# Sharing out the one-hot building for the dense expert gates among Vector, Scalar and GpSimd

A Trainium2 kernel in raw Bass, reviewed for correctness before it was run.

## The reference

~~~python
import jax, jax.numpy as jnp
from jax import lax
import numpy as np
D_MODEL = 1024
BATCH = 1
SEQ = 128
DEPTH = 2
DEC_BATCH = 1
DEC_SEQ = 512
PAST_LEN = 128
GRID_W = 64
CHUNK = 128
D_MIX = D_MODEL
D_GMLP = D_MIX // 2
D_MLSTM = D_MIX - D_GMLP
H_GMLP = 4
H_MLSTM = 4
DH = D_MLSTM // H_MLSTM
CONV_K = 3
N_KEYS = 128
N_EXPERTS = N_KEYS * N_KEYS
PEER_HEADS = 8
PEER_TOPK = 16
D_KEY = 256
D_HALF = D_KEY // 2
N_GATES = 4 * H_MLSTM
D_IN = 2 * D_GMLP + 4 * D_MLSTM + N_GATES
SPLITS = [D_GMLP, 2 * D_GMLP, 2 * D_GMLP + 2 * D_MLSTM, 2 * D_GMLP + 3 * D_MLSTM, 2 * D_GMLP + 4 * D_MLSTM]
EPS = 1e-6
kernel_name = 'hybrid_gmlp_mlstm_peer_diffusion_step'
def rmsnorm(x, w=None):
    xf = x.astype(jnp.float32)
    y = xf * lax.rsqrt(jnp.mean(xf * xf, axis=-1, keepdims=True) + EPS)
    if w is not None:
        y = y * w.astype(jnp.float32)
    return y.astype(x.dtype)
def modulation(cond, w_mod, b_mod):
    m = jax.nn.silu(cond) @ w_mod + b_mod
    return jnp.split(m[:, None, :], 6, axis=-1)
def conv_ctx(x, w):
    S = x.shape[1]
    xp = jnp.pad(x, ((0, 0), (1, 1), (0, 0)))
    return sum(xp[:, j:j + S] * w[1, j] for j in range(CONV_K))
def conv_grid(x, w):
    B, S, C = x.shape
    rows = S // GRID_W
    xp = jnp.pad(x.reshape(B, rows, GRID_W, C), ((0, 0), (1, 1), (1, 1), (0, 0)))
    y = sum(xp[:, i:i + rows, j:j + GRID_W] * w[i, j] for i in range(CONV_K) for j in range(CONV_K))
    return y.reshape(B, S, C)
def chunk_gmlp(u, v, w_s, b_s):
    B, S, _ = u.shape
    nc = S // CHUNK
    vh = rmsnorm(v.reshape(B, S, H_GMLP, D_GMLP // H_GMLP)).reshape(B, nc, CHUNK, H_GMLP, D_GMLP // H_GMLP)
    mixed = jnp.einsum('hts,bcshd->bcthd', w_s, vh) + b_s.T[:, :, None]
    return u * mixed.reshape(B, S, D_GMLP)
def mlstm_scan(q, k, v, ig, lf, C0, n0, m0):
    B, H, S, _ = q.shape
    nc = S // CHUNK
    def to_chunks(a):
        return jnp.moveaxis(a.reshape(B, H, nc, CHUNK, *a.shape[3:]), 2, 0)
    xs = (to_chunks(q), to_chunks(k), to_chunks(v), to_chunks(ig), to_chunks(lf))
    causal = jnp.tril(jnp.ones((CHUNK, CHUNK), dtype=bool))
    def step(carry, inp):
        C, n, m = carry
        qc, kc, vc, ic, fc = inp
        b = jnp.cumsum(fc, axis=-1)
        dmat = jnp.where(causal, b[..., :, None] - b[..., None, :] + ic[..., None, :], -jnp.inf)
        prior = b + m[..., None]
        m_t = jnp.maximum(prior, jnp.max(dmat, axis=-1))
        w_intra = jnp.exp(dmat - m_t[..., None])
        w_prior = jnp.exp(prior - m_t)
        s = jnp.einsum('bhtd,bhsd->bhts', qc, kc) * w_intra
        num = w_prior[..., None] * jnp.einsum('bhtd,bhde->bhte', qc, C) + jnp.einsum('bhts,bhse->bhte', s, vc)
        den = w_prior * jnp.einsum('bhtd,bhd->bht', qc, n) + jnp.sum(s, axis=-1)
        h = num / jnp.maximum(jnp.abs(den), jnp.exp(-m_t))[..., None]
        bL = b[..., -1]
        log_end = bL[..., None] - b + ic
        m_new = jnp.maximum(bL + m, jnp.max(log_end, axis=-1))
        w_end = jnp.exp(log_end - m_new[..., None])
        decay = jnp.exp(bL + m - m_new)
        C_new = decay[..., None, None] * C + jnp.einsum('bhs,bhsd,bhse->bhde', w_end, kc, vc)
        n_new = decay[..., None] * n + jnp.einsum('bhs,bhsd->bhd', w_end, kc)
        return (C_new, n_new, m_new), h
    init = (C0.astype(jnp.float32), n0.astype(jnp.float32), m0.astype(jnp.float32))
    (C, n, m), hs = lax.scan(step, init, xs)
    return jnp.moveaxis(hs, 0, 2).reshape(B, H, S, DH), C, n, m
def token_mixers(h, conv_fn, C0, n0, m0, w_in, b_gate, conv_w, w_s, b_s, norm_w, w_out):
    B, S, _ = h.shape
    u, vs, qk, v, o, g = jnp.split(h @ w_in, SPLITS, axis=-1)
    y_a = chunk_gmlp(u, vs, w_s, b_s)
    q, k = jnp.split(jax.nn.silu(conv_fn(qk, conv_w)), 2, axis=-1)
    def heads(a):
        return a.reshape(B, S, H_MLSTM, DH).transpose(0, 2, 1, 3).astype(jnp.float32)
    q, k, v = heads(q), heads(k) * (DH ** -0.5), heads(v)
    gates = (g.reshape(B, S, 4, H_MLSTM).astype(jnp.float32) + b_gate.astype(jnp.float32)).transpose(2, 0, 3, 1)
    ig_f, lf_f = gates[0], jax.nn.log_sigmoid(gates[1])
    ig_b, lf_b = gates[2], jax.nn.log_sigmoid(gates[3])
    h_f, Cf, nf, mf = mlstm_scan(q, k, v, ig_f, lf_f, C0[:, 0], n0[:, 0], m0[:, 0])
    rev = lambda a: jnp.flip(a, axis=2)
    h_b, Cb, nb, mb = mlstm_scan(rev(q), rev(k), rev(v), rev(ig_b), rev(lf_b), C0[:, 1], n0[:, 1], m0[:, 1])
    hm = (h_f + rev(h_b)).transpose(0, 2, 1, 3)
    hm = rmsnorm(hm).reshape(B, S, D_MLSTM) * norm_w.astype(jnp.float32)
    y_b = hm.astype(h.dtype) * jax.nn.sigmoid(o)
    out = jnp.concatenate([y_a, y_b], axis=-1) @ w_out
    return out, (jnp.stack([Cf, Cb], axis=1), jnp.stack([nf, nb], axis=1), jnp.stack([mf, mb], axis=1))
def peer(h, w_pq, sub_keys, expert_u, expert_v):
    B, S, D = h.shape
    t = h.reshape(-1, D)
    T = t.shape[0]
    qh = (t @ w_pq).reshape(T, PEER_HEADS, 2, D_HALF).astype(jnp.float32)
    scores = jnp.einsum('thpd,hpkd->thpk', qh, sub_keys.astype(jnp.float32))
    s_top, i_top = lax.top_k(scores, PEER_TOPK)
    cand = s_top[:, :, 0, :, None] + s_top[:, :, 1, None, :]
    cand_idx = i_top[:, :, 0, :, None] * N_KEYS + i_top[:, :, 1, None, :]
    best, pos = lax.top_k(cand.reshape(T, PEER_HEADS, -1), PEER_TOPK)
    idx = jnp.take_along_axis(cand_idx.reshape(T, PEER_HEADS, -1), pos, axis=-1)
    gate = jax.nn.softmax(best, axis=-1).astype(h.dtype)
    def block(args):
        tb, ib, gb = args
        act = jax.nn.gelu(jnp.einsum('td,thkd->thk', tb, expert_u[ib]))
        return jnp.einsum('thk,thkd->td', gb * act, expert_v[ib])
    nb = T // CHUNK
    out = lax.map(block, (t.reshape(nb, CHUNK, D), idx.reshape(nb, CHUNK, PEER_HEADS, PEER_TOPK),
                          gate.reshape(nb, CHUNK, PEER_HEADS, PEER_TOPK)))
    return out.reshape(B, S, D)
def layer(x, mod, conv_fn, C0, n0, m0, w_in, b_gate, conv_w, w_s, b_s, norm_w, w_out,
          peer_wq, peer_keys, peer_u, peer_v):
    sh1, sc1, g1, sh2, sc2, g2 = mod
    hin = rmsnorm(x) * (1 + sc1) + sh1
    mix, state = token_mixers(hin, conv_fn, C0, n0, m0, w_in, b_gate, conv_w, w_s, b_s, norm_w, w_out)
    x = x + g1 * mix
    hin = rmsnorm(x) * (1 + sc2) + sh2
    x = x + g2 * peer(hin, peer_wq, peer_keys, peer_u, peer_v)
    return x, state
def setup_inputs(seed: int = 0) -> dict:
    key = jax.random.key(seed)
    ks = jax.random.split(key, 24)
    nrm = lambda k, shape, s: s * jax.random.normal(k, shape, jnp.float32)
    f_off = jnp.linspace(3.0, 6.0, H_MLSTM)
    z_off = jnp.zeros((H_MLSTM,), jnp.float32)
    gate_off = jnp.stack([z_off, f_off, z_off, f_off])
    return {
        'x_prompt': nrm(ks[0], (BATCH, SEQ, D_MODEL), 1.0),
        'x_sample': nrm(ks[1], (DEC_BATCH, DEC_SEQ, D_MODEL), 1.0),
        'state_C': nrm(ks[2], (DEC_BATCH, DEPTH, 2, H_MLSTM, DH, DH), DH ** -0.5),
        'state_n': nrm(ks[3], (DEC_BATCH, DEPTH, 2, H_MLSTM, DH), 1.0),
        'state_m': nrm(ks[4], (DEC_BATCH, DEPTH, 2, H_MLSTM), 0.5),
        'c': nrm(ks[5], (DEC_BATCH, D_MODEL), 1.0),
        'c_ctx': nrm(ks[6], (D_MODEL,), 1.0),
        'w_mod': nrm(ks[7], (DEPTH, D_MODEL, 6 * D_MODEL), 0.5 * D_MODEL ** -0.5),
        'b_mod': nrm(ks[8], (DEPTH, 6 * D_MODEL), 0.02),
        'w_in': nrm(ks[9], (DEPTH, D_MODEL, D_IN), D_MODEL ** -0.5),
        'b_gate': gate_off[None] + nrm(ks[10], (DEPTH, 4, H_MLSTM), 0.1),
        'conv_w': nrm(ks[11], (DEPTH, CONV_K, CONV_K, 2 * D_MLSTM), 0.3),
        'w_s': nrm(ks[12], (DEPTH, H_GMLP, CHUNK, CHUNK), CHUNK ** -0.5),
        'b_s': 1.0 + nrm(ks[13], (DEPTH, H_GMLP, CHUNK), 0.1),
        'mlstm_norm_w': 1.0 + nrm(ks[14], (DEPTH, D_MLSTM), 0.05),
        'w_out': nrm(ks[15], (DEPTH, D_MIX, D_MODEL), D_MIX ** -0.5),
        'peer_wq': nrm(ks[16], (DEPTH, D_MODEL, PEER_HEADS * D_KEY), D_MODEL ** -0.5),
        'peer_keys': nrm(ks[17], (DEPTH, PEER_HEADS, 2, N_KEYS, D_HALF), D_HALF ** -0.5),
        'peer_u': nrm(ks[18], (DEPTH, N_EXPERTS, D_MODEL), D_MODEL ** -0.5),
        'peer_v': nrm(ks[19], (DEPTH, N_EXPERTS, D_MODEL), 0.5),
        'final_norm_w': 1.0 + nrm(ks[20], (D_MODEL,), 0.05),
    }
def reference(x_prompt, x_sample, state_C, state_n, state_m, c, c_ctx, w_mod, b_mod, w_in, b_gate,
              conv_w, w_s, b_s, mlstm_norm_w, w_out, peer_wq, peer_keys, peer_u, peer_v, final_norm_w):
    B = x_prompt.shape[0]
    zC = jnp.zeros((B, 2, H_MLSTM, DH, DH), jnp.float32)
    zn = jnp.zeros((B, 2, H_MLSTM, DH), jnp.float32)
    zm = jnp.zeros((B, 2, H_MLSTM), jnp.float32)
    xp, xs = x_prompt, x_sample
    new_C, new_n, new_m = [], [], []
    for l in range(DEPTH):
        params = (w_in[l], b_gate[l], conv_w[l], w_s[l], b_s[l], mlstm_norm_w[l], w_out[l],
                  peer_wq[l], peer_keys[l], peer_u[l], peer_v[l])
        mod_ctx = modulation(c_ctx[None], w_mod[l], b_mod[l])
        mod_lat = modulation(c, w_mod[l], b_mod[l])
        xp, (Cl, nl, ml) = layer(xp, mod_ctx, conv_ctx, zC, zn, zm, *params)
        xs, _ = layer(xs, mod_lat, conv_grid, state_C[:, l], state_n[:, l], state_m[:, l], *params)
        new_C.append(Cl)
        new_n.append(nl)
        new_m.append(ml)
    y_prompt = rmsnorm(xp, final_norm_w)
    y_sample = rmsnorm(xs, final_norm_w)
    new_state_C = jnp.stack(new_C, axis=1).astype(x_prompt.dtype)
    new_state_n = jnp.stack(new_n, axis=1).astype(x_prompt.dtype)
    new_state_m = jnp.stack(new_m, axis=1).astype(x_prompt.dtype)
    return (y_prompt, y_sample, new_state_C, new_state_n, new_state_m)
_drawn_inputs = setup_inputs
def setup_inputs(seed=0):
    import zlib
    import numpy as np
    out = dict(_drawn_inputs(seed))
    spreads = {}
    factors = {'state_C': 4.438, 'state_n': 4.2, 'state_m': 6.365, 'mlstm_norm_w': 4.339}
    for name, (base, spread) in spreads.items():
        noise = np.random.default_rng([zlib.crc32(name.encode()), seed]).standard_normal(out[name].shape)
        drawn = base * np.exp(spread * noise) if base else spread * noise
        out[name] = __import__('jax').numpy.asarray(drawn.astype(out[name].dtype))
    for name, factor in factors.items():
        out[name] = (out[name] * factor).astype(out[name].dtype)
    return out
~~~

## The kernel before

This version passed the check below.

Parts that the change does not touch are left out, as marked.

~~~python
from contextlib import ExitStack
import concourse.bass as bass
from concourse import mybir
F32 = mybir.dt.float32
U32 = mybir.dt.uint32
ALU = mybir.AluOpType
ACT = mybir.ActivationFunctionType
AX = mybir.AxisListType
P = 128
D = 1024
KD = D // P
SAMPLE_TILES = 4
TILES = SAMPLE_TILES + 1
CTX = TILES - 1
T = TILES * P
NS = SAMPLE_TILES * P
DEPTH = 2
GRID_W = 64
HEADS = 4
DH = 128
R = 2 * HEADS
ROWS = 64
D_G = 512
D_IN = 2 * D_G + 4 * D_G + 4 * HEADS
N_KEYS = 128
N_EXPERTS = N_KEYS * N_KEYS
PH = 8
TOPK = 16
EPS = 1e-6
LOWEST = -3.0e38
DENSE = 3
ND = DENSE * P
GATHERED = (3, 4)
XB, XA = 32, 16
X0 = XB + XA
NX = ND - X0
PARTS, SHARES = P // XB, P // XA
MOVED = 2 * P - X0
USLOTS, VSLOTS = 8, 8
OCT = 8
BLOCKS = 6
KEPT = NX // BLOCKS
GW = NX - KEPT
BY_BLOCK = KEPT // OCT
QUAD = 4
FIRST_AT, NEXT_AT = 0, 24
SLOTS = 80
HIDDEN = TOPK - P // SHARES
BUNITS = P // PARTS // TOPK
FOLD_AT = (7, 14)
ROUNDS = (0, 1, 1 + BUNITS, 1 + BUNITS + PH, 1 + BUNITS + 2 * PH)
UNITS = ROUNDS[-1]
STEADY, BY_STEP = 18, 4
HOTS = 3
BY_SCALAR = (3, 2, 3, 2)
TURNED_AT, COPIED_AT, EXP_AT = 13, 14, 8
HEAVY = (30, 32, 34, 36)
def up_to(n, share):
    return sum(share[m % 4] for m in range(n))
def gathered_done(j):
    begun = HIDDEN + BY_STEP * max(0, min(j, STEADY) - 1)
    steps = range(STEADY, N_KEYS - 1)
    load = lambda s: 2 if s - NEXT_AT in HEAVY else 5
    return begun + (2 * UNITS * TOPK - HIDDEN - BY_STEP * (STEADY - 1)) * sum(load(s) for s in steps if s < j) // sum(load(s) for s in steps)
def rows_before(u, k):
    return u * TOPK + k - HIDDEN
def gathered_op(q):
    p, r = (q + TOPK) // (2 * TOPK), (q + TOPK) % (2 * TOPK)
    if p == 0:
        return "dot", 0, r - TOPK
    if p == UNITS:
        return "add", UNITS - 1, r
    if r == 0 or (r % 2 and r < 2 * TOPK - 1):
        return "dot", p, (r + 1) // 2
    return "add", p - 1, (r - 1) // 2
VA = DH + 1
class Lane:
    def __init__(self, eng, own):
        self.eng, self.own, self.sent, self.settled = eng, own, {}, {}
    def do(self, ins, sem=None):
        sem = self.own if sem is None else sem
        ins.then_inc(sem, 1)
        self.sent[sem.name] = (sem, self.sent.get(sem.name, (sem, 0))[1] + 1)
        return ins
    def settle(self):
        for name, (sem, n) in self.sent.items():
# ... lines 87 to 89 left out
def build(nc, io):
    ctx = ExitStack()
    cleared, made = [], {}
    def sb(name, shape, dt=F32):
        return ctx.enter_context(nc.sbuf_tensor(name, shape, dt))
    def sem(name):
        if name not in made:
            made[name] = ctx.enter_context(nc.semaphore(name))
            cleared.append(made[name])
        return made[name]
    with ctx:
# ... lines 101 to 125 left out
        spare = sb("spare", [P, 2])
        iota_k = sb("iota_k", [P, N_KEYS])
        gate_rows = nc.dram_tensor("gate_rows", (2 * DEPTH, 2 * D), F32, kind="Internal").ap()
        gate_dram = nc.dram_tensor("expert_gates", (N_KEYS // QUAD, P, QUAD * GW), F32, kind="Internal").ap()
        late_rows = nc.dram_tensor("late_rows", (2, P, D), F32, kind="Internal").ap()
        ctx_scores = nc.dram_tensor("context_scores", (P, 2 * D), F32, kind="Internal").ap()
        share_idx = nc.dram_tensor("share_experts", (XA, P), U32, kind="Internal").ap()
        share_gate = nc.dram_tensor("share_gates", (XA, P), F32, kind="Internal").ap()
        minus_m = nc.dram_tensor("minus_m_rows", (DEPTH * R, T), F32, kind="Internal").ap()
        part_rows = nc.dram_tensor("part_rows", (X0, D), F32, kind="Internal").ap()
# ... lines 136 to 138 left out
        ps = ctx.enter_context(nc.psum_tensor("ps", [P, 8, 512], F32))
# ... lines 140 to 179 left out
        gate_b = carve(kn_area, 0, 2, D)
        keys_t = carve(kn_area, 0, 2 * PH, N_KEYS)
        def rows(i):
            return gates_area[0:ROWS, i * T:(i + 1) * T]
# ... lines 184 to 189 left out
        NB_ = len(GATHERED)
# ... lines 191 to 202 left out
        eq_a = y_nat[:, 0:3, :]
        gate_s = [carve(big, 5120 + n * N_KEYS * KEPT, N_KEYS, KEPT) for n in range(2)]
        hot1 = carve(big, 21504, HOTS, OCT, P)
        hot2 = carve(big, 21504 + HOTS * OCT * P, HOTS, OCT, P)
        choice_t = carve(gates_area, 4 * T, 2, 3 * P)
        sc_b = carve(big, 27648, 2, 2 * PH, P)
        sc_4 = h_t[:, :, ND:T]
# ... lines 210 to 248 left out
        NB = DEPTH * 6
        NQ = D // 4
# ... lines 251 to 253 left out
        s_gu = [ctx.enter_context(nc.semaphore(f"u_row_{k}")) for k in range(USLOTS)]
        s_gv = [ctx.enter_context(nc.semaphore(f"v_row_{k}")) for k in range(VSLOTS)]
        TAIL = GATHERED + (2, 1, 0)
        for l in range(DEPTH):
            L = slice(l, l + 1)
# ... lines 259 to 341 left out
            JO = [0, 4, 1, 5, 2, 6, 3, 7]
            UO = (0, 3, 1, 2, CTX)
            NQK = 3 if first else 4
            U_DONE = (1, 2, 4, 6, 7)
            NPROJ = 4 * TILES
# ... lines 347 to 352 left out
            def mix_sync(sp):
# ... lines 354 to 371 left out
                sp.dma_start(bst[:, :], of("b_st", "a p h -> p (a h)")).then_inc(s_load, 16)
                sp.dma_start(normw, of("mlstm_norm_w", "a n -> a n").broadcast_to([P, D_G])).then_inc(s_load, 16)
                if first:
                    for j in range(3, 10):
# ... lines 376 to 390 left out
                sp.dma_start(gate1_b.rearrange("p c d -> p (c d)"),
                             gate_rows[2 * l:2 * l + 1].broadcast_to([P, 2 * D])).then_inc(s_grl, 16)
                sp.wait_ge(s_sc, HEADS)
                sp.wait_ge(s_kt, TILES)
# ... lines 395 to 420 left out
            def mix_tensor(pe):
# ... lines 422 to 481 left out
                pe.wait_ge(s_w[0], 16)
                for n, j in enumerate(JO):
                    if n == 1:
                        pe.wait_ge(s_gb, 3)
# ... lines 486 to 519 left out
                if first:
                    pe.wait_ge(s_gr, 2 * DEPTH)
                for q, row in enumerate((g_a, g_wp, g_em, g_we)):
                    for c in range(TILES):
                        n = (q * TILES + c) * ROWS
                        pe.transpose(ps[:, 4 + n // 512, n % 512:n % 512 + ROWS], row[:, c * P:(c + 1) * P], ident[0:ROWS, 0:ROWS])
                for r in range(R):
                    row = 32 * (r // HEADS) + r % HEADS
                    last = pe.matmul(ps[:, 7, r * TILES:(r + 1) * TILES], ident[0:ROWS, row:row + 1].broadcast_to([ROWS, P]),
                                     small[:, 2, :], start=True, stop=True)
                last.then_inc(s_ct, 1)
# ... lines 531 to 644 left out
            def mix_scalar(act):
# ... lines 646 to 709 left out
                act.dma_start(p_w.rearrange("p r t -> p (r t)"),
                              minus_m[R * l:R * (l + 1), :].rearrange("(o r) t -> o (r t)", o=1).broadcast_to([P, R * T])).then_inc(s_nm, 16)
                if first:
                    mod_rows(10)
# ... lines 714 to 798 left out
            def mix_pool(pool):
# ... lines 800 to 824 left out
                for n in range(R):
                    h, d = n // 2, n % 2
                    pool.wait_ge(s_e1, n + 1)
                    v = p_w[:, d * HEADS + h, :].rearrange("p (c t) -> p c t", t=P)
                    pool.tensor_tensor(v, v, cap[:, d:d + 1, :].broadcast_to([P, TILES, P]), ALU.add).then_inc(s_e2, 1)
                pool.wait_ge(s_pe, TILES)
                pool.wait_ge(s_cc, 1)
# ... lines 832 to 844 left out
            def mix_vector(dve):
                lane = Lane(dve, own)
                def mod_columns(j):
                    ll, m = j // 6, j % 6
                    dve.wait_ge(s_mcol, j + 1)
                    for n in range(2):
                        last = dve.scalar_tensor_tensor(
                            out=mod_t[:, ll, 8 * m:8 * m + 8, :].rearrange("p (q s) c -> p s q c", s=2)[:, n],
                            in0=ps[:, 7, n * P:(n + 1) * P].rearrange("p (q c) -> p q c", q=4)[:, :, 0:2],
                            scalar=1.0 if m in (1, 4) else 0.0,
                            in1=bmod_t[:, ll, 8 * m:8 * m + 8].rearrange("p (q s) -> p s q", s=2)[:, n].unsqueeze(2).broadcast_to([P, 4, 2]),
                            op0=ALU.add, op1=ALU.add)
                    last.then_inc(s_mod, 1)
# ... lines 858 to 959 left out
                by_c = lambda row: row.rearrange("p (c t) -> p c t", t=P)
                spread = lambda q: small[:, q, :].unsqueeze(2).broadcast_to([ROWS, TILES, P])
                lane.do(dve.tensor_scalar(g_nm, g_m, -1.0, None, ALU.mult))
                lane.do(dve.tensor_tensor(by_c(g_wp), by_c(g_m), spread(0), ALU.subtract))
# ... lines 964 to 983 left out
                for h in range(HEADS):
                    for d in range(2):
# ... lines 986 to 988 left out
                        v = p_w[:, r, :].rearrange("p (c t) -> p c t", t=P)
                        dve.tensor_tensor(v, v, cols[:, 0, :, r:r + 1].broadcast_to([P, TILES, P]), ALU.add).then_inc(s_e1, 1)
                    dve.wait_ge(s_sc, h + 1)
                    for d in range(2):
# ... lines 993 to 1005 left out
                lane.settle()
                lane.do(dve.tensor_tensor(v20, v20, rs2.unsqueeze(2).broadcast_to([P, 20, DH]), ALU.mult), s_vh)
                dve.wait_ge(s_pe, 3 * TILES)
                for h in range(HEADS):
# ... lines 1010 to 1043 left out
                def heads(t, x):
# ... lines 1045 to 1061 left out
                    lane.do(dve.tensor_tensor(h4[:, :, :, 0:DH], h4[:, :, :, 0:DH],
                                              den[:, 1, :].rearrange("p (h d) -> p h d", d=2).unsqueeze(3).broadcast_to([P, 2, 2, DH]), ALU.mult))
                    lane.settle()
                    lane.do(dve.tensor_tensor(hm[:, 2 * x * DH:(2 * x + 2) * DH].rearrange("p (h e) -> p h e", e=DH),
# ... lines 1066 to 1143 left out
            s_am = sem("scaled_one_hots")
            s_oh2 = sem("pool_one_hots")
            s_f = sem("gates_formed")
            s_fe = sem("gates_evacuated")
# ... lines 1148 to 1168 left out
            NG = len(GATHERED)
            G0 = GATHERED[0]
            SKIPPED = X0 // OCT
            GROUPS = DENSE * (P // OCT) - SKIPPED
            UNIT = [(i, t, u - ROUNDS[i]) for i, t in enumerate((CTX, G0, CTX, G0)) for u in range(ROUNDS[i], ROUNDS[i + 1])]
# ... lines 1174 to 1177 left out
            def stream(sp, j, par):
                e = bass.ds(l * N_KEYS + j, 1)
                return (lambda: sp.dma_start(u_s[par], io["peer_ut"][e].rearrange("a p (k e) -> p (a k) e", e=P)).then_inc(s_us[par], 16),
                        lambda: sp.dma_start(v_s[par], io["peer_v"].rearrange("(e p) d -> e p d", p=P)[e].rearrange("a p d -> p (a d)")).then_inc(s_vs[par], 16))
            with nc.Block() as block:
                @block.sync
                def _(sp):
# ... lines 1185 to 1202 left out
                    for t in range(XA):
                        sp.dma_start(y_nat[SHARES * t:SHARES * (t + 1), CTX, :],
                                     part_rows[XB + t:XB + t + 1, :].broadcast_to([SHARES, D])).then_inc(s_qr, 16)
                    for part in range(PARTS):
                        sp.dma_start(y_nat[XB * part:XB * (part + 1), G0, :], part_rows[0:XB, :]).then_inc(s_qr, 16)
                    sp.wait_ge(s_s, 4 * PH)
                    sp.dma_start(gate_b.rearrange("p c d -> p (c d)"),
                                 gate_rows[2 * l + 1:2 * l + 2].broadcast_to([P, 2 * D])).then_inc(s_grl, 16)
                    sp.wait_ge(s_sbe, 2 * PH)
                    sp.dma_start(ctx_scores.rearrange("p (g k) -> p g k", k=P), sc_b[:, 1, :, :]).then_inc(s_qs, 16)
# ... lines 1213 to 1243 left out
                    scores_of(2, 0, 1)
                    with sp.Fori(0, N_KEYS // 8 - 1) as m:
                        four_steps(2 * m, 0)
                        four_steps(2 * m + 1, 1)
                    four_steps(N_KEYS // 4 - 2)
                    scores_of(N_KEYS - 1, 1, N_KEYS - 2)
                    values_of(N_KEYS - 2, 0, N_KEYS - 3)
                    values_of(N_KEYS - 1, 1, N_KEYS - 2)
                    if not final:
                        next_weights(sp, l + 1)
                        sp.wait_ge(s_wg, (8 if first else 4) * 16)
                    else:
                        sp.dma_start(fw, io["final_norm_w"].broadcast_to([P, D])).then_inc(s_in, 16)
                        for n, t in enumerate(TAIL):
                            if t in GATHERED:
                                sp.wait_ge(s_xg, n + 1)
# ... lines 1260 to 1265 left out
                def _(pe):
# ... lines 1267 to 1307 left out
                    def choices(i):
                        pe.wait_ge(s_ch, i + 1)
                        for q, src in enumerate((exp_i1, exp_i2, exp_gate)):
                            last = pe.transpose(ps[:, 4 + i % 2, q * P:(q + 1) * P], src[:, i, :], ident[:, :])
                        last.then_inc(s_ft, 1)
                    pe.wait_ge(s_nat, NG + 1)
                    for g in range(2 * PH + 1):
                        if g == TURNED_AT:
                            choices(0)
                        if g < 2 * PH:
                            pe.wait_ge(s_qe, 2 * PH + g - 1)
                            for k in range(KD):
                                last = pe.matmul(ps[:, g % 2, 0:NG * P], wq[g // PH][:, k, (g % PH) * P:(g % PH + 1) * P], h_t[:, k, ND:T],
                                                 start=(k == 0), stop=(k == KD - 1))
                            last.then_inc(s_q, 1)
                        if g >= 1:
                            f = g - 1
                            pe.wait_ge(s_qe, 2 * PH + f + 1)
                            if f >= 2:
                                pe.wait_ge(s_sbe, f - 1)
                            for t in range(NG):
                                last = pe.matmul(ps[:, 6 + f % 2, t * P:(t + 1) * P], q_g[:, f % 2, t * P:(t + 1) * P],
                                                 keys_t[:, f, :], start=True, stop=True)
                            last.then_inc(s_s, 1)
                    pe.wait_ge(s_top, PH)
                    pe.wait_ge(s_sbe, 2 * PH)
                    for n in range(GROUPS):
                        i, g = (n + SKIPPED) // 16, (n + SKIPPED) % 16
                        if g == 8 and i + 1 < DENSE:
                            choices(i + 1)
                        pe.wait_ge(s_oh, 2 * n + 2)
                        pe.wait_ge(s_am, up_to(n + 1, BY_SCALAR))
                        pe.wait_ge(s_oh2, n + 1)
                        if n >= 2:
                            pe.wait_ge(s_fe, n - 1)
                        for tt in range(OCT):
                            last = pe.matmul(pair(n % 2)[:, tt * P:(tt + 1) * P], hot2[:, n % HOTS, tt, :], hot1[:, n % HOTS, tt, :],
                                             start=True, stop=True)
                        last.then_inc(s_f, 1)
                    def scores(par, u_count, free):
                        pe.wait_ge(s_us[par], u_count)
                        if free is not None:
                            pe.wait_ge(s_ge, free)
                        for k in range(KD):
                            last = pe.matmul(ps[:, 6 + par, 0:NX], u_s[par][:, k, :], h_t[:, k, X0:ND], start=(k == 0), stop=(k == KD - 1))
                        last.then_inc(s_a, 1)
                    def products(par, v_count, ready, first=False, last_step=False):
                        pe.wait_ge(s_vs[par], v_count)
                        pe.wait_ge(s_h, ready)
                        for n in range(2):
                            last = pe.matmul(ps[:, 4 + n, :], h_s[par][:, MOVED:NX], v_s[par][:, n * 512:(n + 1) * 512],
                                             start=first, stop=False, skip_group_check=True)
                        if last_step:
                            last.then_inc(s_fin, 1)
                        for n in range(KD):
                            last = pe.matmul(turned(n, X0, 2 * P), v_s[par][:, n * P:(n + 1) * P],
                                             h_s[par][:, 0:MOVED], start=first and n % 2 == 0, stop=False, skip_group_check=True)
                        if last_step:
                            last.then_inc(s_fin, 1)
                        else:
                            last.then_inc(s_g2, 1)
                    def folded(i):
                        pe.wait_ge(s_fm, i + 1)
# ... lines 1371 to 1377 left out
                    products(0, 16, 1, first=True)
                    for i, (m0, m1) in enumerate(((0, FOLD_AT[0]), FOLD_AT, (FOLD_AT[1], N_KEYS // 2 - 1))):
                        with pe.Fori(m0, m1) as m:
                            scores(0, 16 * (m + 2), 2 * m + 1)
# ... lines 1382 to 1384 left out
                        if i < 2:
                            folded(i)
                    products(1, 16 * (N_KEYS // 2), N_KEYS, last_step=True)
                    for n in range(KD):
                        if n < 4:
# ... lines 1390 to 1398 left out
                def _(act):
# ... lines 1400 to 1414 left out
                    def choices(i):
                        act.wait_ge(s_ft, i + 1)
                        act.activation(choice_t[:, i % 2, :], ps[:, 4 + i % 2, 0:3 * P], ACT.Copy).then_inc(s_ce, 1)
                    for g in range(2 * PH + 1):
                        if g == EXP_AT:
# ... lines 1420 to 1430 left out
                    def evacuate(n):
# ... lines 1432 to 1434 left out
                        act.wait_ge(s_f, n + 1)
                        act.activation(gate_s[b % 2][:, :, OCT * g:OCT * (g + 1)], pair(n % 2).rearrange("p (t j) -> p j t", j=P),
                                       ACT.Copy).then_inc(s_fe, 1)
                    for n in range(GROUPS):
                        i, g = (n + SKIPPED) // 16, (n + SKIPPED) % 16
                        if n == HOTS:
                            act.wait_ge(s_sbe, 2 * PH)
                            act.activation(sc_4, sc_b[:, 0, :, :].rearrange("p (k a) b -> p k (a b)", a=2), ACT.Copy).then_inc(s_sbe, 1)
                        if g == 10 and i + 1 < DENSE:
                            choices(i + 1)
                        act.wait_ge(s_oh, 2 * n + 1)
                        for tt in range(BY_SCALAR[n % 4]):
                            t = 2 * P + OCT * g + tt
                            act.activation(hot1[:, n % HOTS, tt, :], hot1[:, n % HOTS, tt, :], ACT.Identity,
                                           scale=choice_t[:, i % 2, t:t + 1]).then_inc(s_am, 1)
                        if n >= 1:
                            evacuate(n - 1)
                    evacuate(GROUPS - 1)
                    act.wait_ge(s_fe, GROUPS)
                    def gelu(j, par):
# ... lines 1455 to 1457 left out
                        act.activation(gelu_s[par], ps[:, 6 + par, 0:NX], ACT.Gelu_apprx_tanh).then_inc(s_ge, 1)
                    for j in range(N_KEYS):
                        gelu(j, j % 2)
                        if j == FIRST_AT + 7:
# ... lines 1462 to 1502 left out
                def _(dve):
# ... lines 1504 to 1541 left out
                    def ranks_of_slots(pos, row, col, rowf, colf, ranks):
                        tail, wide = pos.bitcast(F32), row.bitcast(F32)
                        lane.settle()
                        lane.do(dve.tensor_scalar(row, pos, 3, None, ALU.logical_shift_right))
# ... lines 1546 to 1549 left out
                        lane.settle()
                        lane.do(dve.scalar_tensor_tensor(out=tail, in0=rowf, scalar=9.0, in1=colf, op0=ALU.is_equal, op1=ALU.mult))
                        lane.do(dve.tensor_scalar(wide, rowf, 1.0, 8.0, ALU.is_equal, ALU.mult))
                        lane.settle()
                        lane.do(dve.tensor_scalar(rowf, rowf, -1.0, 0.0, ALU.add, ALU.max))
                        lane.do(dve.tensor_tensor(colf, colf, tail, ALU.subtract))
                        lane.settle()
                        lane.do(dve.tensor_tensor(ranks[0], rowf, tail, ALU.add))
                        lane.do(dve.tensor_tensor(ranks[1], colf, wide, ALU.add))
                        lane.settle()
                    def compare(u, eq, ranks):
                        s, half, x = u // 4, u // 2 % 2, u % 2
                        lane.do(dve.tensor_tensor(by_ranks(eq[:, u % 3, :]),
                                                  ranks[x][:, s, half * 64:half * 64 + 64].unsqueeze(2).broadcast_to([P, 64, TOPK]),
                                                  iota16[:, :].unsqueeze(1).broadcast_to([P, 64, TOPK]), ALU.is_equal), s_eq)
                    def resolve(u, count, t0, eq):
                        s, half, x = u // 4, u // 2 % 2, u % 2
# ... lines 1567 to 1571 left out
                    def shift(t0, t1, gate_x):
                        v = by_head(exp_gate[:, t0:t1, :])
                        lane.do(dve.tensor_tensor(by_head(gate_x), v, v[:, :, 0:1].broadcast_to([P, (t1 - t0) * PH, TOPK]), ALU.subtract), s_b7)
                    def softmax(t0, t1, count):
                        v = by_head(exp_gate[:, t0:t1, :])
# ... lines 1577 to 1581 left out
                        lane.settle()
                        lane.do(dve.tensor_tensor(v, v, sm.unsqueeze(2).broadcast_to([P, (t1 - t0) * PH, TOPK]), ALU.mult))
                        lane.settle()
                    def expert_rows(tile, flat):
                        lane.do(dve.scalar_tensor_tensor(out=flat, in0=exp_i1[:, tile, :], scalar=float(N_KEYS), in1=exp_i2[:, tile, :],
                                                         op0=ALU.mult, op1=ALU.add))
                        lane.settle()
# ... lines 1589 to 1626 left out
                            dve.engine_nop().then_inc(s_ch, 1)
                    expert_rows(0, colf_a[:, 0, :])
                    def keys_of_slots(rank, x, keys, eq, dst, h0, h1):
                        v = keys.rearrange("p t (h x) a -> p (t h) x a", x=2)
                        n = (h1 - h0) * TOPK
                        for a in range(TOPK):
                            lane.do(dve.scalar_tensor_tensor(
                                out=eq[:, 0:n * TOPK].rearrange("p (h k a) -> p h k a", k=TOPK, a=TOPK)[:, :, :, a],
                                in0=rank[:, 0, h0 * TOPK:h1 * TOPK].rearrange("p (h k) -> p h k", k=TOPK), scalar=float(a),
                                in1=v[:, h0:h1, x, a:a + 1].broadcast_to([P, h1 - h0, TOPK]), op0=ALU.is_equal, op1=ALU.mult))
                        lane.settle()
                        lane.do(dve.tensor_reduce(dst[:, h0 * TOPK:h1 * TOPK], eq[:, 0:n * TOPK].rearrange("p (s a) -> p s a", a=TOPK),
                                                  AX.X, ALU.add))
                        lane.settle()
                    def first_half(h, top, index, src, dst):
                        first_max(h, top, src)
                        cut_first(h, top, src, dst)
                        first_index(h, top, index, src)
                    def second_half(h, top, index, dst):
                        second_max(h, top, dst)
                        dve.engine_nop().then_inc(s_tv, 1)
                        second_index(h, top, index, dst)
                    src_4 = lambda h: (lambda x, t: sc_4[:, h, x * P:(x + 1) * P])
                    dst_4 = lambda x, t: cut_4[:, x, :]
                    for n in range(GROUPS):
                        i, g = (n + SKIPPED) // 16, (n + SKIPPED) % 16
                        if n == 0 or g == 0:
                            dve.wait_ge(s_ce, i + 1)
                        if n >= HOTS:
                            dve.wait_ge(s_f, n + 1 - HOTS)
                        wide = [P, OCT, N_KEYS]
                        for q, hot in enumerate((hot1, hot2)):
                            dve.tensor_tensor(hot[:, n % HOTS, :, :], iota_k[:, :].unsqueeze(1).broadcast_to(wide),
                                              ps[:, 4 + i % 2, q * P + OCT * g:q * P + OCT * (g + 1)].unsqueeze(2).broadcast_to(wide),
                                              ALU.is_equal).then_inc(s_oh, 1)
                    def weigh(j, par, past):
                        by_block = lambda v: v[:, 0:GW].rearrange("p (b t) -> p b t", t=KEPT)
                        dve.wait_ge(s_ge, j + 1)
                        dve.wait_ge(s_gs[j // QUAD % 2], 16 * (j // (2 * QUAD) + 1))
                        if past is not None:
                            dve.wait_ge(s_g2, past)
                        dve.tensor_tensor(by_block(h_s[par]), by_block(gelu_s[par]),
                                          g_s[j // QUAD % 2].rearrange("p (b s t) -> p b s t", s=QUAD, t=KEPT)[:, :, j % QUAD, :], ALU.mult)
                        dve.tensor_tensor(h_s[par][:, GW:NX], gelu_s[par][:, GW:NX], gate_s[1][:, j, :], ALU.mult).then_inc(s_h, 1)
                    dve.wait_ge(s_sbe, 2 * PH + 1)
                    dve.wait_ge(s_f, GROUPS)
                    dve.wait_ge(s_qd, 16 * (2 * PARTS + 2))
                    for h in range(2):
                        first_half(h, top_4, index_4, src_4(h), dst_4)
                        second_half(h, top_4, index_4, dst_4)
                    def dot(u, k):
                        tile, at = UNIT[u][1], k % USLOTS
                        dve.wait_ge(s_gu[at], 16 * landed(u, k, USLOTS))
                        dve.tensor_tensor_reduce(out=u_ring[at], in0=u_ring[at], in1=y_nat[:, tile, :],
                                                 scale=1.0, scalar=0.0, op0=ALU.mult, op1=ALU.add,
                                                 accum_out=act_c[:, k:k + 1]).then_inc(s_dot, 1)
                    def gathered_weights(u):
                        i, tile, h = UNIT[u]
                        gates = (a_gate, part_gate[:, 0, :], exp_gate[:, G0, :], exp_gate[:, CTX, :])[i]
                        at = slice(0 if u else HIDDEN, TOPK)
                        dve.wait_ge(s_act, u + 1)
                        dve.wait_ge(s_ax, i + 1 + rows_before(u, at.start))
                        lane.do(dve.tensor_tensor(wact[:, at], act_c[:, at], gates[:, h * TOPK:h * TOPK + TOPK - at.start], ALU.mult))
                        lane.settle()
# ... lines 1691 to 1791 left out
                    dve.wait_ge(s_grl, 32)
                    for j in range(N_KEYS):
                        weigh(j, j % 2, j - 1 if j >= 2 else None)
                        choose_first(j - FIRST_AT)
# ... lines 1796 to 1803 left out
                    dve.tensor_tensor(y_turned[:, 4:8, :].rearrange("p (b n) t -> p b n t", n=2),
                                      ps[:, 2:4, :].rearrange("p b (n t) -> p b n t", n=2),
                                      mod[:, 44:48, 0:1].rearrange("p (b n) c -> p b n c", n=2).broadcast_to([P, 2, 2, 2 * P]),
                                      ALU.mult).then_inc(s_yd, 1)
                    root(1)
# ... lines 1809 to 1816 left out
                        root(n)
                        dense_rows(n)
                    lane.settle()
                @block.gpsimd
                def _(pool):
                    mix_pool(pool)
                    def pairs(h, top, cand):
                        n = cand.shape[1]
                        one, two = top[:, :, 2 * h, :], top[:, :, 2 * h + 1, :]
                        pool.tensor_tensor(cand[:, :, h, 0:16], one[:, :, 0:1].broadcast_to([P, n, 16]), two, ALU.add).then_inc(s_cd, 1)
                        pool.tensor_tensor(cand[:, :, h, 16:72].rearrange("p t (a b) -> p t a b", b=8),
                                           one[:, :, 1:8].unsqueeze(3).broadcast_to([P, n, 7, 8]),
                                           two[:, :, 0:8].unsqueeze(2).broadcast_to([P, n, 7, 8]), ALU.add).then_inc(s_cd, 1)
                        pool.tensor_tensor(cand[:, :, h, 72:80], one[:, :, 8:16], two[:, :, 0:1].broadcast_to([P, n, 8]), ALU.add).then_inc(s_cd, 1)
                    def keys_of_ranks(u, count, eq, top_if):
                        s, half, x = u // 4, u // 2 % 2, u % 2
                        pool.wait_ge(s_eq, count)
                        v = eq[:, u % 3, :].rearrange("p (h a b) -> p h a b", h=4, b=TOPK)
                        key = top_if[:, s, 8 * half + x:8 * half + 8:2, :]
                        pool.tensor_tensor(v, v, key.unsqueeze(2).broadcast_to([P, 4, TOPK, TOPK]), ALU.mult).then_inc(s_pm, 1)
                    for h in range(PH):
                        pool.wait_ge(s_tv, h + 1)
                        pairs(h, top_va, cand_a)
                    for u in range(4 * DENSE):
                        keys_of_ranks(u, u + 1, eq_a, top_ifa)
                    for n in range(GROUPS):
                        i, g = (n + SKIPPED) // 16, (n + SKIPPED) % 16
                        if n == 0 or g == 0:
                            pool.wait_ge(s_ce, i + 1)
                        some = BY_SCALAR[n % 4]
                        rest = hot1[:, n % HOTS, some:OCT, :]
                        pool.wait_ge(s_oh, 2 * n + 1)
                        pool.tensor_tensor(rest, rest, choice_t[:, i % 2, 2 * P + OCT * g + some:2 * P + OCT * (g + 1)].unsqueeze(2)
                                           .broadcast_to([P, OCT - some, N_KEYS]), ALU.mult).then_inc(s_oh2, 1)
                    def rows_at(u, k):
                        i, tile, h = UNIT[u]
                        if i == 0:
                            return a_idx[:, k - HIDDEN:k - HIDDEN + 1]
                        at = slice(h * TOPK + k, h * TOPK + k + 1)
                        return part_idx[:, 0, at] if i == 1 else exp_idx[:, GATHERED[i - 2], at]
                    def u_row(n):
                        u, k = (n + HIDDEN) // TOPK, (n + HIDDEN) % TOPK
                        if n >= USLOTS:
                            pool.wait_ge(s_dot, n - USLOTS + 1)
                        pool.indirect_dma_start(
                            out=u_ring[k % USLOTS], out_offset=None, in_=io["peer_u"][:, :],
                            in_offset=bass.IndirectOffsetOnAxis(ap=rows_at(u, k), axis=0),
                        ).then_inc(s_gu[k % USLOTS], 16)
                    def v_row(n):
                        u, k = (n + HIDDEN) // TOPK, (n + HIDDEN) % TOPK
                        if n >= VSLOTS:
                            past = n - VSLOTS
                            pool.wait_ge(s_ax, UNIT[(past + HIDDEN) // TOPK][0] + 1 + past + 1)
                        pool.indirect_dma_start(
                            out=v_ring[:, k % VSLOTS, :], out_offset=None, in_=io["peer_v"][:, :],
                            in_offset=bass.IndirectOffsetOnAxis(ap=rows_at(u, k), axis=0),
                        ).then_inc(s_gv[k % VSLOTS], 16)
                    pool.wait_ge(s_qd, 16 * (2 * PARTS + 2))
                    pool.wait_ge(s_gst[0], 16 * 3)
                    for n in range(USLOTS):
                        u_row(n)
                    pool.wait_ge(s_sbe, 2 * PH + 1)
                    pool.wait_ge(s_f, GROUPS)
                    for q in range(HIDDEN, 2 * TOPK * UNITS):
# ... lines 1881 to 1897 left out
                    if final:
                        pool.wait_ge(s_in, 16)
                        for n, t in enumerate(GATHERED):
                            pool.wait_ge(s_xr, n + 1)
                            pool.tensor_tensor(y_nat[:, t, :], y_nat[:, t, :], fw, ALU.mult).then_inc(s_xg, 1)
# ... lines 1903 to 1922 left out
def kernel(**inputs):
# ... lines 1924 to 1937 left out
    arrays = {
# ... lines 1939 to 1947 left out
        "w_out": a["w_out"], "peer_wq": a["peer_wq"],
        "keys_t": a["peer_keys"].reshape(DEPTH, 2 * PH, N_KEYS, DH).transpose(0, 3, 1, 2),
        "peer_u": a["peer_u"].reshape(DEPTH * N_EXPERTS, D), "peer_v": a["peer_v"].reshape(DEPTH * N_EXPERTS, D),
        "peer_ut": a["peer_u"].reshape(DEPTH * N_KEYS, N_KEYS, KD, P).transpose(0, 3, 2, 1).reshape(DEPTH * N_KEYS, P, D),
        "final_norm_w": a["final_norm_w"].reshape(1, D),
    }
# ... lines 1954 to 1959 left out
    io = {k: nc.dram_tensor(f"in_{k}", v.shape, mybir.dt.from_np(v.dtype), kind="ExternalInput").ap() for k, v in arrays.items()}
    io.update({k: nc.dram_tensor(f"out_{k}", s, F32, kind="ExternalOutput").ap() for k, s in outs.items()})
# ... lines 1962 to 1967 left out
~~~

## The change

The dense gate phase builds two one-hot operands for each group of eight tokens, and Vector carries most of that work. The change takes the last token of each group's `hot1` from Vector and has GpSimd form it in one `tensor_scalar`, comparing `iota_k` with the first key index and multiplying by the gate, both read from `choice_t`. Vector's first comparison shrinks to seven tokens and GpSimd's scaling of the rest shrinks by one. `s_oh2` now counts two increments per group, and the matmul's wait is scaled to match.

~~~diff
--- before.py
+++ after.py
@@ -52,8 +52,9 @@
 UNITS = ROUNDS[-1]
 STEADY, BY_STEP = 18, 4
 HOTS = 3
 BY_SCALAR = (3, 2, 3, 2)
+WHOLE = 1
 TURNED_AT, COPIED_AT, EXP_AT = 13, 14, 8
 HEAVY = (30, 32, 34, 36)
 def up_to(n, share):
     return sum(share[m % 4] for m in range(n))
@@ -1336,9 +1337,9 @@
                         if g == 8 and i + 1 < DENSE:
                             choices(i + 1)
                         pe.wait_ge(s_oh, 2 * n + 2)
                         pe.wait_ge(s_am, up_to(n + 1, BY_SCALAR))
-                        pe.wait_ge(s_oh2, n + 1)
+                        pe.wait_ge(s_oh2, (WHOLE + 1) * (n + 1))
                         if n >= 2:
                             pe.wait_ge(s_fe, n - 1)
                         for tt in range(OCT):
                             last = pe.matmul(pair(n % 2)[:, tt * P:(tt + 1) * P], hot2[:, n % HOTS, tt, :], hot1[:, n % HOTS, tt, :],
@@ -1653,12 +1654,11 @@
                         if n == 0 or g == 0:
                             dve.wait_ge(s_ce, i + 1)
                         if n >= HOTS:
                             dve.wait_ge(s_f, n + 1 - HOTS)
-                        wide = [P, OCT, N_KEYS]
-                        for q, hot in enumerate((hot1, hot2)):
-                            dve.tensor_tensor(hot[:, n % HOTS, :, :], iota_k[:, :].unsqueeze(1).broadcast_to(wide),
-                                              ps[:, 4 + i % 2, q * P + OCT * g:q * P + OCT * (g + 1)].unsqueeze(2).broadcast_to(wide),
+                        for q, hot, m in ((0, hot1, OCT - WHOLE), (1, hot2, OCT)):
+                            dve.tensor_tensor(hot[:, n % HOTS, 0:m, :], iota_k[:, :].unsqueeze(1).broadcast_to([P, m, N_KEYS]),
+                                              ps[:, 4 + i % 2, q * P + OCT * g:q * P + OCT * g + m].unsqueeze(2).broadcast_to([P, m, N_KEYS]),
                                               ALU.is_equal).then_inc(s_oh, 1)
                     def weigh(j, par, past):
                         by_block = lambda v: v[:, 0:GW].rearrange("p (b t) -> p b t", t=KEPT)
                         dve.wait_ge(s_ge, j + 1)
@@ -1843,12 +1843,16 @@
                         i, g = (n + SKIPPED) // 16, (n + SKIPPED) % 16
                         if n == 0 or g == 0:
                             pool.wait_ge(s_ce, i + 1)
                         some = BY_SCALAR[n % 4]
-                        rest = hot1[:, n % HOTS, some:OCT, :]
+                        for tt in range(OCT - WHOLE, OCT):
+                            t = OCT * g + tt
+                            pool.tensor_scalar(hot1[:, n % HOTS, tt, :], iota_k[:, :], choice_t[:, i % 2, t:t + 1],
+                                               choice_t[:, i % 2, 2 * P + t:2 * P + t + 1], ALU.is_equal, ALU.mult).then_inc(s_oh2, 1)
+                        rest = hot1[:, n % HOTS, some:OCT - WHOLE, :]
                         pool.wait_ge(s_oh, 2 * n + 1)
-                        pool.tensor_tensor(rest, rest, choice_t[:, i % 2, 2 * P + OCT * g + some:2 * P + OCT * (g + 1)].unsqueeze(2)
-                                           .broadcast_to([P, OCT - some, N_KEYS]), ALU.mult).then_inc(s_oh2, 1)
+                        pool.tensor_tensor(rest, rest, choice_t[:, i % 2, 2 * P + OCT * g + some:2 * P + OCT * (g + 1) - WHOLE].unsqueeze(2)
+                                           .broadcast_to([P, OCT - WHOLE - some, N_KEYS]), ALU.mult).then_inc(s_oh2, 1)
                     def rows_at(u, k):
                         i, tile, h = UNIT[u]
                         if i == 0:
                             return a_idx[:, k - HIDDEN:k - HIDDEN + 1]
~~~

## The check

The check is the build for the chip, then a run in the instruction-level simulator with its race detector on. The run must end, and the outputs must be finite and agree with the reference within bounds. The ways it can end:

A. it passes
B. a data race: two accesses to the same memory (SBUF, PSUM or DRAM) that nothing orders, a PSUM bank conflict among them
C. a semaphore race: a wait that different increments can meet, or an increment or clear that is not ordered with a wait and can change what the wait sees
D. deadlock or hang: instructions wait on each other for ever, whether the build finds the cycle, the simulator stops, or the run times out
E. NaN or inf turns up in an output or on the way
F. wrong values: finite, but they differ from the reference by more than the check allows
G. a read of memory that was never written or still holds another tile's data, or an access out of bounds
H. the build refuses the kernel: no space, an operand or instruction that the hardware rules do not allow, or a check of the builder such as low-precision accumulation
I. the chip stops the program with an error

## The review, before the run

**Indices and operands.** `choice_t[:, i % 2, :]` is a copy of three transposed blocks: first keys at 0, second keys at P, gates at 2P. The new instruction reads column `t` for the key and `2 * P + t` for the gate, with `t = OCT * g + tt`. Both are right for `hot1`, and the result equals the old compare followed by scale. The argument order matches the Vector calls of `tensor_scalar`. All operands are in SBUF, so GpSimd touches no PSUM. Safe.

**Coverage.** Scalar scales tokens 0 to `some`, GpSimd scales `some:OCT - WHOLE`, and the new instruction makes token 7. `some` is 2 or 3, so 4 or 5 tokens remain. No token is missed or scaled twice. `hot2` still has all eight.

**`s_oh2` counts.** GpSimd gives two increments per group from one in-order queue. `pe.wait_ge(s_oh2, (WHOLE + 1) * (n + 1))` is met only after both of group n. Safe.

**`s_oh` counts.** Still two per group. The waits for `2 * n + 1` and `2 * n + 2` keep their meaning.

**`choice_t` lifetime.** GpSimd waits for `s_ce` at `i + 1` before its first read of a block. `choices(2)` overwrites slot 0 only after the PE has passed groups of block 1, which needed GpSimd's increments there. Safe.

**Deadlock.** The new instruction adds no wait and runs earlier than the old one did. No cycle appears.

**Reuse of the `hot1` slots.** This deserves the least trust. There are `HOTS = 3` slots. Group n overwrites what the PE reads in group n − 3, and those reads are done only when `s_f >= n - 2`. Vector enforces this itself with `dve.wait_ge(s_f, n + 1 - HOTS)`.

GpSimd never waits on `s_f` inside this loop. In the old code it inherited the order through `pool.wait_ge(s_oh, 2 * n + 1)`, which came before its only write of the group. The new write of token 7 stands ahead of that wait.

At n = 3, GpSimd's last wait was `s_oh >= 5`, from group 2. Vector's groups 0 to 2 have no `s_f` wait at all. GpSimd may therefore write `hot1[:, 0, 7, :]` while the PE still has to read it in group 0's eighth matmul.

In general, GpSimd enters group n knowing `s_oh >= 2n - 1`. Vector's group n − 1 had waited for `s_f >= n - 3`, so groups up to n − 4 are done. The PE's group n − 3 is not covered, which is exactly one group short. The `s_ce` wait at `g == 0` adds nothing: at n = 10 it refers to a copy that Scalar made near group 4.

In time the PE probably finishes first, because Vector makes several more large comparisons in between. The numbers could therefore come out right. Timing is not an order, though, and a race detector should report a GpSimd write against a PE read with no semaphore path. GpSimd's own write of group n − 3 to the same bytes is likewise not confirmed by a wait.

Group 0 has a smaller form of the same doubt. `hot1` is carved from `big`, and inside this loop GpSimd's first write follows only the wait `s_ce >= 1`, no longer Vector's first comparison. Any earlier user of those bytes that only Vector had waited for, and that none of GpSimd's earlier waits covers, is now exposed. The omitted lines leave this open.

The repair is `pool.wait_ge(s_f, n + 1 - HOTS)` for n >= HOTS ahead of the new instruction, or moving that instruction below the `s_oh` wait.

**Numerics.** The indices are small integers held in fp32, so equality is exact, and multiplying by the gate adds no new rounding.

Chances: A 11%, B 80%, C 3%, D 1%, E 1%, F 1%, G 1%, H 2%, I 0%.

Forecast: B

## The result

The version failed with a data race.

~~~text
RaceCondition: Single-core race (core 0)
WRITE(big) without proper synchronization with prior op WRITE(big) which is Pool instruction #76, but this WRITE is only synchronized with Pool instructions through #75.
Prior Instruction I-8671 :  PL TensorScalarPtr wait:S[choices_copied]>=1 out=[dt.float32@big_set+22400:[[32000, 128], [1, 128]]] in=[dt.float32@iota_k_set:[[128, 128], [1, 128]], dt.float32@gates_area_set+2615:[[4688, 128], [1, 1]], dt.float32@gates_area_set+2871:[[4688, 128], [1, 1]]] op0=AluOpType.is_equal reverse0=False op1=AluOpType.mult reverse1=False apply_transpose=False is_tensor_scalar_addr=False is_scalar_tensor_tensor=False is_tensor_tensor_scan=False negate_second_output=False  update:S[pool_one_hots]++1
Current Instruction I-8680 :  PL TensorScalarPtr out=[dt.float32@big_set+22400:[[32000, 128], [1, 128]]] in=[dt.float32@iota_k_set:[[128, 128], [1, 128]], dt.float32@gates_area_set+2639:[[4688, 128], [1, 1]], dt.float32@gates_area_set+2895:[[4688, 128], [1, 1]]] op0=AluOpType.is_equal reverse0=False op1=AluOpType.mult reverse1=False apply_transpose=False is_tensor_scalar_addr=False is_scalar_tensor_tensor=False is_tensor_tensor_scan=False negate_second_output=False  update:S[pool_one_hots]++1
~~~

## The repair

A later version passed the same check. Against the failing version:

~~~diff
--- before.py
+++ after.py
@@ -1838,18 +1838,20 @@
                         pool.wait_ge(s_tv, h + 1)
                         pairs(h, top_va, cand_a)
                     for u in range(4 * DENSE):
                         keys_of_ranks(u, u + 1, eq_a, top_ifa)
                     for n in range(GROUPS):
                         i, g = (n + SKIPPED) // 16, (n + SKIPPED) % 16
                         if n == 0 or g == 0:
                             pool.wait_ge(s_ce, i + 1)
                         some = BY_SCALAR[n % 4]
+                        if n >= HOTS:
+                            pool.wait_ge(s_f, n + 1 - HOTS)
                         for tt in range(OCT - WHOLE, OCT):
                             t = OCT * g + tt
                             pool.tensor_scalar(hot1[:, n % HOTS, tt, :], iota_k[:, :], choice_t[:, i % 2, t:t + 1],
                                                choice_t[:, i % 2, 2 * P + t:2 * P + t + 1], ALU.is_equal, ALU.mult).then_inc(s_oh2, 1)
                         rest = hot1[:, n % HOTS, some:OCT - WHOLE, :]
                         pool.wait_ge(s_oh, 2 * n + 1)
                         pool.tensor_tensor(rest, rest, choice_t[:, i % 2, 2 * P + OCT * g + some:2 * P + OCT * (g + 1) - WHOLE].unsqueeze(2)
                                            .broadcast_to([P, OCT - WHOLE - some, N_KEYS]), ALU.mult).then_inc(s_oh2, 1)
                     def rows_at(u, k):
~~~

## Why

**The fault.** The change gives GpSimd its own first write of token 7 in each group's `hot1` slot:

`pool.tensor_scalar(hot1[:, n % HOTS, tt, :], iota_k[:, :], ...).then_inc(s_oh2, 1)`

It stands before `pool.wait_ge(s_oh, 2 * n + 1)`. The slots repeat every `HOTS = 3` groups, so group n overwrites group n − 3. In the old code that `s_oh` wait came before GpSimd's only write of the group, and it carried the reuse order.

**Old chain.** `s_oh >= 2n + 1` means that Vector has finished the first comparison of group n. Vector had passed `dve.wait_ge(s_f, n + 1 - HOTS)` before that. `s_f >= n - 2` means that the PE's matmuls of group n − 3 are complete. The PE had in turn waited on `s_oh2` for GpSimd's work on that group. So GpSimd's old write and the PE's read were both behind it.

**New order.** On entering group n, GpSimd's latest `s_oh` wait is the one from group n − 1, `s_oh >= 2n - 1`. Vector's group n − 1 had waited for `s_f >= n - 3`, which covers the PE through group n − 4. That is one group short, and the `s_ce` wait at `g == 0` rests on still older groups. At n = 3 the last wait was `s_oh >= 5`, and Vector's groups 0 to 2 wait for no `s_f`.

**The message counted out.** `hot1` starts at 21504 in `big`. Slot 0, token 7 is 21504 + 7·128 = 22400, the address of both writes. `choice_t` starts at 4·T = 2560 in `gates_area`.
- The prior instruction reads key column 2615 − 2560 = 55 = 8·6 + 7, so g = 6. With `SKIPPED` = 48 // 8 = 6, that is n = 0. Its `choices_copied` wait is the one that `n == 0` emits.
- The current instruction reads column 2639 − 2560 = 79 = 8·9 + 7, so g = 9 and n = 3. It carries no wait.

The detector does not count program order on Pool as completion. The current write knows Pool only through #75, and the group 0 write is #76.

**The repair.** `pool.wait_ge(s_f, n + 1 - HOTS)` for `n >= HOTS`, ahead of the `tensor_scalar`, removes it. At n = 3 it asks for `s_f >= 1`, which is given by the last matmul of group 0. That matmul follows `pe.wait_ge(s_oh2, (WHOLE + 1) * (n + 1))`, that is 2, so both GpSimd increments of group 0 are behind it. The PE's read and GpSimd's old write are therefore both ordered before the new write.

This is a cure and not a silencing, because the wait names the event that frees the slot. It adds no cycle: the PE's group n − 3 needs nothing from GpSimd's group n. Both added lines, the condition and the wait, belong to the cure.

The seven-token comparison, the shortened `rest` slice, the doubled `s_oh2` count and the operand columns are unchanged by the repair and had no part in the fault. Placing the new write below the `s_oh` wait would restore the old chain (not run).

**Not settled.** Only one report is shown; the race of the GpSimd write against the PE's read follows from the code but was not printed. Whether any value came out wrong is not shown.

## On a chip

By the code it could do harm: nothing holds GpSimd's group n write back until the PE has read token 7 of group n − 3, and the overview page of the Trainium skill (Trainium Architecture — The Big Picture) calls unsynchronised access by independent engines to the same memory a real hazard, which here would give finite but wrong gates. The printed Pool-to-Pool pair is less clearly harmful, since by the skill's GPSIMD Engine Reference each core handles its own partitions of an elementwise instruction and takes instructions in turn. Nothing shown says whether the timing on a chip would ever let the write overtake the read.

## The review in hindsight

The forecast was right. The deciding step was "The new write of token 7 stands ahead of that wait", followed by the count that GpSimd enters group n with `s_oh >= 2n - 1` and so is "exactly one group short". The case n = 3 on slot 0, token 7 is the one in the tool's message, and the first of the two proposed repairs is the one that passed.

Two details differ. The review put the GpSimd write against the PE's read first, and gave the pair that the tool printed, GpSimd's write against its own write of group n − 3, only one sentence at the end. Both come from the same missing order.

The side doubt about group 0, that an earlier user of `big` might be exposed, was not borne out: the repair adds no wait for groups 0 to 2 and that version passed the check. The review had left this open and did not rest the forecast on it.

## What to carry to other kernels

When a change adds a write ahead of an existing wait, ask what that wait ordered besides its plain purpose: a wait for a producer may also have carried, through that producer's own waits, the permission to reuse a slot. Count for the first reuse trip, here n = `HOTS`, which semaphore values the writing engine has already seen, and follow them to the last reader of that slot. Count an engine's own earlier write to the slot as well, since this detector does not accept program order on Pool as completion.
